# A change to a kernel

A Trainium2 kernel in Tile for eight cores. Each change is traced through the code before it is run; then its result is given, and at the end why.

## The inputs

From the reference program:

~~~python
D_MODEL = 1024
BATCH = 1
SEQ = 512
DEPTH = 1
CHUNK = 64
HEAD_DIM = 64
Q_BLOCK = 128
A_HEADS = 4
A_QK = A_HEADS * 2 * HEAD_DIM
A_WIDTH = A_HEADS * 2 * HEAD_DIM
B_HEADS = 8
B_KV_HEADS = 2
B_WINDOW_CHUNKS = 2
B_WIDTH = B_HEADS * HEAD_DIM
B_KV = B_KV_HEADS * HEAD_DIM
C_HEADS = 8
C_LEFT_CHUNKS = 8
C_WIDTH = C_HEADS * HEAD_DIM
C_MAX_REL = 256
C_REL_SIZE = C_MAX_REL + CHUNK
T5_BUCKETS = 32
T5_MAX_DIST = 128
D_FF = 2816
CONV_W = 3
N_BRANCHES = 3
EPS = 1e-6
NEG_INF = -1e30
IN_SIZES = [A_QK, A_QK, A_WIDTH, B_WIDTH, B_KV, B_KV, C_WIDTH, C_WIDTH, C_WIDTH]
IN_COLS = sum(IN_SIZES)
SPLIT_POINTS = [int(v) for v in np.cumsum(IN_SIZES)[:-1]]
kernel_name = "hybrid_gated_streaming_encoder"
_drawn_inputs = setup_float32
def setup_float32(seed: int = 0) -> dict:
    key = jax.random.key(0)
    ks = jax.random.split(key, 24)
    def nrm(k, shape, scale):
        return jax.random.normal(k, shape, jnp.float32) * scale
    return {
        'x': nrm(ks[0], (BATCH, SEQ, D_MODEL), 1.0),
        'w_in': nrm(ks[1], (DEPTH, D_MODEL, IN_COLS), D_MODEL ** -0.5),
        'lambda_q1': nrm(ks[2], (DEPTH, HEAD_DIM), 0.1),
        'lambda_k1': nrm(ks[3], (DEPTH, HEAD_DIM), 0.1),
        'lambda_q2': nrm(ks[4], (DEPTH, HEAD_DIM), 0.1),
        'lambda_k2': nrm(ks[5], (DEPTH, HEAD_DIM), 0.1),
        'subln_g': 1.0 + nrm(ks[6], (DEPTH, 2 * HEAD_DIM), 0.02),
        't5_table': nrm(ks[7], (T5_BUCKETS, A_HEADS + B_HEADS), 0.5),
        'sinks': nrm(ks[8], (DEPTH, B_HEADS), 0.5),
        'c_rel_table': nrm(ks[9], (DEPTH, C_REL_SIZE, C_HEADS), 0.5),
        'w_proj_a': nrm(ks[10], (DEPTH, A_WIDTH, D_MODEL), A_WIDTH ** -0.5),
        'w_proj_b': nrm(ks[11], (DEPTH, B_WIDTH, D_MODEL), B_WIDTH ** -0.5),
        'w_proj_c': nrm(ks[12], (DEPTH, C_WIDTH, D_MODEL), C_WIDTH ** -0.5),
        'w_gate': nrm(ks[13], (DEPTH, D_MODEL, N_BRANCHES * D_MODEL), D_MODEL ** -0.5),
        'b_gate': nrm(ks[14], (DEPTH, N_BRANCHES * D_MODEL), 0.1),
        'w_out': nrm(ks[15], (DEPTH, D_MODEL, D_MODEL), D_MODEL ** -0.5),
        'g_pre_mix': 1.0 + nrm(ks[16], (DEPTH, D_MODEL), 0.02),
        'g_post_mix': 1.0 + nrm(ks[17], (DEPTH, D_MODEL), 0.02),
        'g_pre_ffn': 1.0 + nrm(ks[18], (DEPTH, D_MODEL), 0.02),
        'g_post_ffn': 1.0 + nrm(ks[19], (DEPTH, D_MODEL), 0.02),
        'w_ffn_up': nrm(ks[20], (DEPTH, D_MODEL, 2 * D_FF), D_MODEL ** -0.5),
        'conv_w': nrm(ks[21], (DEPTH, CONV_W, 2 * D_FF), CONV_W ** -0.5),
        'conv_b': nrm(ks[22], (DEPTH, 2 * D_FF), 0.02),
        'w_ffn_down': nrm(ks[23], (DEPTH, D_FF, D_MODEL), D_FF ** -0.5),
    }
def setup_float32(seed=0):
    import zlib
    import numpy as np
    out = dict(_drawn_inputs(seed))
    spreads = {}
    factors = {'subln_g': 3.289,
     'sinks': 64.0,
     'g_post_mix': 3.477,
     'g_pre_ffn': 3.493,
     'g_post_ffn': 17.39,
     'conv_b': 3.564}
    for name, (base, spread) in spreads.items():
        noise = np.random.default_rng([zlib.crc32(name.encode()), seed]).standard_normal(out[name].shape)
        drawn = base * np.exp(spread * noise) if base else spread * noise
        out[name] = __import__('jax').numpy.asarray(drawn.astype(out[name].dtype))
    for name, factor in factors.items():
        out[name] = (out[name] * factor).astype(out[name].dtype)
    return out
def setup_inputs():
    return {k: jnp.asarray(v).astype(jnp.bfloat16) for k, v in setup_float32(0).items()}
~~~

## The kernel

This version passes the check below. Parts that the changes do not touch are left out, as marked.

~~~python
import numpy as np
import ml_dtypes
import concourse.bass as bass
from concourse import mybir
BF = mybir.dt.bfloat16
F32 = mybir.dt.float32
AF = mybir.ActivationFunctionType
OP = mybir.AluOpType
GROUPS = [list(range(8))]
NEG = -1e30
def input_shard_spec():
    return {"w_ffn_down": (None, ("core_a", "core_b", "hbm"), None)}
def _consts():
    ident = np.eye(128, dtype=np.float32)
    anti = ident[::-1].copy()
    p = np.arange(128)
    quarter = (p[:, None] % 32 == p[None, :] % 32).astype(np.float32) / 1024.0
    mats = np.concatenate([ident, anti, quarter], axis=1).astype(ml_dtypes.bfloat16)
    rel = np.arange(640) - 511
    n = np.abs(rel)
    large = 8 + sum((n >= b).astype(np.int64) for b in (12, 16, 23, 32, 46, 64, 91))
    bucket = np.where(rel > 0, 16, 0) + np.where(n < 8, n, large)
# ... lines 23 to 43 left out
def kernel(tc, ins, outs):
# ... lines 45 to 59 left out
    ):
        def keep(name, shape, dt=BF, tag=None):
            return kp.tile(shape, dt, name=name, tag=tag or name)
        def bank():
            return pp.tile([128, 512], F32, name="bank", tag="bank")
        def tbank():
            return pp.tile([128, 1024], BF, name="tbank", tag="bank")
        xt = [keep(f"xt{h}", [128, 2, 1024], tag=f"xd{h}") for h in range(2)]
        mats = keep("mats", [128, 384])
        ident, anti, quart_b = mats[:, 0:128], mats[:, 128:256], mats[:, 256:384]
# ... lines 70 to 76 left out
        t5 = keep("t5", [32, 9])
        btab = keep("btab", [64, 1792])
        crel = keep("crel", [64, 5, 2])
        sel = keep("sel", [128, 4, 128])
        lamr = keep("lamr", [128, 4, 64])
# ... lines 82 to 98 left out
        wd = keep("wd", [128, 3, 1024])
        def conv_loads():
            for g in range(2):
                s0 = pg * 352 + 2816 * g
                r0 = 12 * g
                for j in range(3):
                    nc.gpsimd.dma_start(
                        crows[r0 + 2 * j : r0 + 2 * j + 2, :],
                        cw[j, bass.ds(s0, 256)].rearrange("(m c) -> m c", c=128),
                    )
                nc.gpsimd.dma_start(crows[r0 + 6 : r0 + 9, 0:96], cw[:, bass.ds(s0 + 256, 96)])
                nc.gpsimd.dma_start(
                    crows[r0 + 9 : r0 + 11, :], cb[0, bass.ds(s0, 256)].rearrange("(m c) -> m c", c=128)
                )
                nc.gpsimd.dma_start(crows[r0 + 11 : r0 + 12, 0:96], cb[:, bass.ds(s0 + 256, 96)])
        def load_cols(dst, src, start, n):
            nc.sync.dma_start(dst, src[:, bass.ds(start, n)].rearrange("(k p) c -> p k c", p=128))
        def first_loads():
            nc.vector.memset(warm[:], 0.0)
            nc.vector.memset(ones[:], 1.0)
            nc.vector.memset(crows[:], 0.0)
            nc.gpsimd.memset(nhalf[:], -0.5)
            for a in range(2):
                nc.sync.dma_start(xt[0][:, a, :], x[128 * a : 128 * a + 128, :])
            nc.scalar.dma_start(grow1[:], ins["g_pre_mix"][:, :])
            nc.scalar.dma_start(mats[:], mats_d[:, :])
            nc.scalar.dma_start(
                btab[:], onehot_d[bass.ds(pa // 4, 1), :].rearrange("o (p c) -> (o p) c", p=64)
            )
            nc.gpsimd.dma_start(
                crel[:], ins["c_rel_table"][0][:, bass.ds(pg % 4 * 2, 2)].rearrange("(j p) h -> p j h", p=64)
            )
            nc.gpsimd.dma_start(t5[:], ins["t5_table"][:, bass.ds(pg % 4, 9)])
            load_cols(wq[:], w_in, base, 128)
            load_cols(wk[:], w_in, base + 512, 128)
            nc.sync.dma_start(xt[1][:], x[256:512, :].rearrange("(a p) d -> p a d", p=128))
        def qkb_loads():
            load_cols(wqkb[:, :, 0:64], w_in, ps * 64 + 1536, 64)
            load_cols(wqkb[:, :, 64:128], w_in, (ps // 4) * 64 + 2048, 64)
        def lam_loads():
            nc.gpsimd.dma_start(sel[:], sel_d[bass.ds(pg, 1), :].to_broadcast([128, 512]))
            nc.gpsimd.dma_start(sink_b[:], ins["sinks"][0:1, bass.ds(pg, 1)].to_broadcast([128, 1]))
            nc.gpsimd.dma_start(
                rows[0:3, :], ins["b_gate"][0].rearrange("(b c) -> b c", c=1024)[:, bass.ds(pg * 128, 128)]
            )
            nc.gpsimd.dma_start(rows[3:4, :], ins["subln_g"][:, :])
            for j, nm in enumerate(("lambda_q1", "lambda_k1", "lambda_q2", "lambda_k2")):
                nc.gpsimd.dma_start(lamr[:, j, :], ins[nm][0:1, :].to_broadcast([128, 64]))
        def second_loads():
            load_cols(wv[:, :, 0:128], w_in, base + 1024, 128)
            load_cols(wv[:, :, 128:192], w_in, (ps // 4) * 64 + 2176, 64)
            for b in range(3):
                load_cols(wg[:, :, b, :], w_gate, ps * 128 + 1024 * b, 128)
            for dst, nm, rowp in ((wpb, "w_proj_b", 64), (wpa, "w_proj_a", 128), (wpc, "w_proj_c", 128)):
                nc.sync.dma_start(
                    dst[:], ins[nm][0][:, bass.ds(ps * 128, 128)].rearrange("(k p) c -> p k c", p=rowp)
                )
            nc.sync.dma_start(expand[:], expand_d[:, :].rearrange("r (g p) -> r g p", g=3))
            for j, nm in enumerate(("g_post_mix", "g_pre_ffn", "g_post_ffn")):
                nc.sync.dma_start(grow_in[4 * j : 4 * j + 4, :], ins[nm][0].rearrange("(q c) -> q c", c=256))
            nc.sync.dma_start(wo[:], ins["w_out"][0].rearrange("(k p) c -> p k c", p=128))
            for h in range(2):
                xsrc = x[bass.ds(ps * 16 + 256 * h, 16), :]
                nc.sync.dma_start(
                    xn[h][:],
                    bass.AP(xsrc.tensor, xsrc.offset, [[128 * 1024, 2], [1024, 16], [1, 1024]]),
                )
            for g in range(2):
                load_cols(wu[:, :, 352 * g : 352 * g + 352], ins["w_ffn_up"][0], ps * 352 + 2816 * g, 352)
            nc.sync.dma_start(wd[:, 0:2, :], ins["w_ffn_down"][0][0:256, :].rearrange("(m p) c -> p m c", p=128))
            nc.sync.dma_start(wd[0:96, 2, :], ins["w_ffn_down"][0][256:352, :])
        grow = {nm: keep("row_" + nm, [128, 256]) for nm in ("g_post_mix", "g_pre_ffn", "g_post_ffn")}
        def expand_rows():
            for j, nm in enumerate(("g_post_mix", "g_pre_ffn", "g_post_ffn")):
                pb = bank()
                nc.tensor.matmul(pb[:, 0:256], expand[:, j, :], grow_in[:], start=True, stop=True)
                nc.scalar.activation(grow[nm][:], pb[:, 0:256], AF.Copy, scale=0.5 if j == 0 else 1.0)
# ... lines 176 to 190 left out
        hs = [[keep(f"hs{g}{m}", [128, 514]) for m in range(3)] for g in range(2)]
        def late_consts():
            nc.vector.tensor_copy(quart[:], quart_b)
            for g in range(2):
                for m in range(3):
                    nc.gpsimd.memset(hs[g][m][:, 0:2], 0.0)
        def rsqrt(dst, src, eps):
            if eps:
                nc.vector.tensor_scalar(dst, src, eps, None, OP.add)
            nc.gpsimd.tensor_tensor(dst, dst, nhalf[:, 0 : dst.shape[-1]], OP.pow)
        def run(*gens):
            live = list(gens)
            while live:
                for g in list(live):
                    try:
                        next(g)
                    except StopIteration:
                        live.remove(g)
        def warm_up(n):
            pb = bank()
            for _ in range(n):
                nc.tensor.matmul(pb[:, :], warm[:, 0:128], warm[:], start=True, stop=True)
        ut = [keep(f"ut{h}", [128, 8, 256]) for h in range(2)]
        xss = {}
        xgs = {}
        def g_bcast():
            for j in range(2):
                pb = bank()
                nc.tensor.matmul(pb[:], ones[:], grow1[:, 512 * j : 512 * j + 512], start=True, stop=True)
                nc.vector.tensor_copy(grow_b[:, 512 * j : 512 * j + 512], pb[:])
        def x_stats(h):
            ss = wp.tile([128, 2], F32, name="xss")
            for a in range(2):
                ja = wp.tile([128, 1024], BF, name="junka", tag="pt")
                nc.scalar.activation(ja[:], xt[h][:, a, :], AF.Square, scale=1.0 / 32.0, accum_out=ss[:, a : a + 1])
                nc.gpsimd.tensor_scalar(ss[:, a : a + 1], ss[:, a : a + 1], 1e-6, None, OP.add)
                nc.gpsimd.tensor_tensor(ss[:, a : a + 1], ss[:, a : a + 1], nhalf[:, 0:1], OP.pow)
            xss[h] = ss
        def x_g(h):
            xgs[h] = []
            for a in range(2):
                nc.vector.tensor_tensor(xt[h][:, a, :], xt[h][:, a, :], grow_b[:], OP.mult)
        xs_t = {}
        def x_scale(h):
            for a in range(2):
                xs = wp.tile([128, 1024], BF, name="xs")
                nc.vector.tensor_scalar(xs[:], xt[h][:, a, :], xss[h][:, a : a + 1], None, OP.mult)
                xs_t[h, a] = xs
        def prep_x(h):
            for a in range(2):
                xs = xs_t[h, a]
                tb = tbank()
                for k in range(8):
                    nc.tensor.transpose(tb[:, 128 * k : 128 * k + 128], xs[:, 128 * k : 128 * k + 128], ident)
                sl = slice(128 * a, 128 * a + 128)
                tv = tb[:].rearrange("p (k t) -> p k t", k=8)
                nc.vector.tensor_copy(ut[h][:, 0:4, sl], tv[:, 0:4, :])
                nc.scalar.copy(ut[h][:, 4:8, sl], tv[:, 4:8, :])
                yield
        m_ac = [keep(f"m_ac{m}", [128, 512], BF) for m in range(2)]
        m_b = keep("m_b", [128, 256], BF)
        gall = keep("gall", [1, 1664], tag="wd")
        hank = keep("hank", [128, 1280])
        def bias_a():
            eye = btab[:, 1024:1088]
            mm = nc.tensor.matmul
            for m in range(2):
                lo, hi = bank(), bank()
                c = lambda j: crel[:, j, m : m + 1]
                mm(lo[0:1, :], t5[:, 0:1], btab[0:32, 0:512], start=True, stop=False)
                mm(lo[0:1, 0:255], c(0), btab[:, 1088:1343], start=False, stop=False)
                for j in range(4):
                    mm(lo[0:1, 255 + 64 * j : 319 + 64 * j], c(j), eye, start=False, stop=False)
                mm(lo[0:1, 511:512], c(4), eye[:, 0:1], start=False, stop=True)
                mm(hi[0:1, 0:128], t5[:, 0:1], btab[0:32, 512:640], start=True, stop=False)
                mm(hi[0:1, 0:63], c(4), eye[:, 1:64], start=False, stop=False)
                mm(hi[0:1, 63:128], c(4), btab[:, 1343:1408], start=False, stop=True)
                if m == 0:
                    mm(hi[0:1, 128:512], t5[:, 4:5], btab[0:32, 640:1024], start=True, stop=False)
                    mm(hi[0:1, 128:512], t5[:, 8:9], btab[0:32, 1408:1792], start=False, stop=True)
                nc.vector.tensor_copy(gall[:, 640 * m : 640 * m + 512], lo[0:1, :])
                nc.scalar.copy(gall[:, 640 * m + 512 : 640 * m + 640], hi[0:1, 0:128])
                if m == 0:
                    nc.scalar.copy(gall[:, 1280:1664], hi[0:1, 128:512])
                yield
        def bias_b(ms):
            for m in ms:
                n = 512 if m < 2 else 256
                src = gall[:, 640 * m : 640 * m + 128]
                src = bass.AP(src.tensor, src.offset, [list(src.ap[0]), [1, 128], [1, n]])
                nc.sync.dma_start(hank[:, 512 * m : 512 * m + n], src)
        def bias_c(m):
            n = 512 if m < 2 else 256
            pb = bank()
            nc.tensor.matmul(pb[:, 0:n], anti, hank[:, 512 * m : 512 * m + n], start=True, stop=True)
            dst = m_ac[m] if m < 2 else m_b
            (nc.vector.tensor_copy if m == 0 else nc.scalar.copy)(dst[:], pb[:, 0:n])
            if m < 2:
                nc.vector.memset(m_ac[m][0:64, 448:512], NEG)
            else:
                nc.vector.memset(m_b[0:64, 0:64], NEG)
                nc.vector.memset(m_b[0:64, 192:256], NEG)
                nc.vector.memset(m_b[64:128, 0:128], NEG)
# ... lines 294 to 296 left out
        kb = keep("kb", [64, 512])
        v0 = keep("v0", [128, 4, 128])
        v1 = keep("v1", [128, 4, 128])
        vb = keep("vb", [128, 4, 64])
        a1 = keep("a1", [128, 128])
        gcol = keep("gcol", [128, 1], F32)
        def lam_prep():
            nc.vector.tensor_copy(sel_f[:, 0:1], sel[:, 2, 0:1])
            nc.vector.tensor_copy(sel_f[:, 1:2], sel[:, 3, 0:1])
            nc.vector.tensor_copy(sink_f[:], sink_b[:])
            dots = keep("dots", [128, 2], F32)
            junk = keep("lamjunk", [128, 64], F32)
            for j in range(2):
                nc.vector.tensor_tensor_reduce(
                    junk[:], lamr[:, 2 * j, :], lamr[:, 2 * j + 1, :], 1.0, 0.0, OP.mult, OP.add, dots[:, j : j + 1]
                )
            ee = keep("lamexp", [128, 2], F32)
            nc.scalar.activation(ee[:], dots[:], AF.Exp)
            lam = keep("lam", [128, 1], F32)
            nc.vector.tensor_tensor(lam[:], ee[:, 0:1], ee[:, 1:2], OP.subtract)
            nc.vector.tensor_scalar(lam[:], lam[:], 0.2, None, OP.add)
            nc.vector.tensor_scalar(lam[:], lam[:], is_a, is_c, OP.mult, OP.add)
            nc.vector.tensor_scalar(a1[:], sel[:, 1, :], lam[:], None, OP.mult)
        def col_prep():
            tp = tbank()
            nc.tensor.transpose(tp[:, 0:4], rows[:], ident[0:4, 0:4])
            nc.vector.tensor_copy(cols[:], tp[:, 0:4])
            nc.vector.tensor_scalar(gcol[:], cols[:, 3:4], 0.8, is_a, OP.mult, OP.mult)
            nc.vector.tensor_scalar(gcol[:], gcol[:], is_c, None, OP.add)
            nc.vector.tensor_scalar(cols[:, 0:3], cols[:, 0:3], 0.5, None, OP.mult)
        def conv_prep():
            tp = tbank()
            nc.tensor.transpose(tp[:, 0:24], crows[:], ident[0:24, 0:24])
            nc.vector.tensor_copy(ccol[:], tp[:, 0:24])
            for m in range(3):
                for j in range(3):
                    c = 2 * j + m if m < 2 else 6 + j
                    nc.gpsimd.tensor_scalar(diag[:, m, j, :], ident, ccol[:, c : c + 1], None, OP.mult)
        def in_qk(h):
            sl = slice(256 * h, 256 * h + 256)
            for wt, kind in ((wq, "q"), (wk, "k"), (wqkb, "b")):
                pb = bank()
                for k in range(8):
                    nc.tensor.matmul(pb[:, 0:256], wt[:, k, :], ut[h][:, k, :], start=k == 0, stop=k == 7)
                if kind == "q":
                    nc.scalar.activation(qt[:, sl], pb[:, 0:256], AF.Copy, scale=0.125)
                elif kind == "k":
                    nc.vector.tensor_copy(kt[:, sl], pb[:, 0:256])
                else:
                    nc.scalar.activation(qb[:, sl], pb[0:64, 0:256], AF.Copy, scale=0.125)
                    nc.vector.tensor_copy(kb[:, sl], pb[64:128, 0:256])
                yield
        def in_v(h):
            for a in range(2):
                t = 2 * h + a
                pb = bank()
                for k in range(8):
                    nc.tensor.matmul(
                        pb[:, 0:192], ut[h][:, k, 128 * a : 128 * a + 128], wv[:, k, :], start=k == 0, stop=k == 7
                    )
                nc.vector.tensor_tensor(v0[:, t, :], pb[:, 0:128], sel[:, 0, :], OP.mult)
                nc.vector.tensor_tensor(v1[:, t, :], pb[:, 0:128], a1[:], OP.mult)
                nc.scalar.copy(vb[:, t, :], pb[:, 128:192])
                yield
        ysa = [keep(f"ysa{h}", [128, 256]) for h in range(2)]
        ysb = [keep(f"ysb{h}", [64, 256]) for h in range(2)]
        att = [{}, {}]
        def spans(t):
            n = 128 * (t + 1)
            nb = 128 if t == 0 else 256
            return [(0, n), (512, n), (1024, nb)], 128 * t + 128 - nb
        def att_start(h):
            st = att[h]
            st["mx"] = wp.tile([128, 6], F32, name="mx")
            st["ng"] = wp.tile([128, 6], F32, name="ng")
            st["sm"] = wp.tile([128, 8], F32, name="sm")
            st["rc"] = wp.tile([128, 6], F32, name="rc")
            st["sp"] = [wp.tile([128, 1280], F32, name="sp") for _ in range(2)]
            st["pr"] = [wp.tile([128, 1280], BF, name="pr") for _ in range(2)]
            st["pt"] = [None, None]
        def score(h, a, m):
            st = att[h]
            t = 2 * h + a
            q0 = 128 * t
            sps, kb0 = spans(t)
            o, w = sps[m]
            sb = bank()
            if m < 2:
                r = slice(64 * m, 64 * m + 64)
                nc.tensor.matmul(sb[:, 0:w], qt[r, q0 : q0 + 128], kt[r, 0:w], start=True, stop=True)
                bias = m_ac[m][:, 512 - w : 512]
                init = -3.0e38
            else:
                nc.tensor.matmul(sb[:, 0:w], qb[:, q0 : q0 + 128], kb[:, kb0 : kb0 + w], start=True, stop=True)
                bias = m_b[:, 256 - w : 256]
                init = sink_f[:]
            c = 3 * a + m
            nc.vector.tensor_tensor_reduce(
                st["sp"][a][:, o : o + w], sb[:, 0:w], bias, 1.0, init, OP.add, OP.max, st["mx"][:, c : c + 1]
            )
            nc.vector.tensor_scalar(st["ng"][:, c : c + 1], st["mx"][:, c : c + 1], -1.0, None, OP.mult)
        def expo(h, a, m):
            st = att[h]
            sm = st["sm"]
            c = 3 * a + m
            o, w = spans(2 * h + a)[0][m]
            nc.scalar.activation(
                st["pr"][a][:, o : o + w],
                st["sp"][a][:, o : o + w],
                AF.Exp,
                bias=st["ng"][:, c : c + 1],
                accum_out=sm[:, c : c + 1],
            )
            if m == 2:
                nc.scalar.activation(sm[:, 6 + a : 7 + a], sink_f[:], AF.Exp, bias=st["ng"][:, c : c + 1])
# ... lines 412 to 419 left out
        def p_trans(h, a, m, eng):
            st = att[h]
            t = 2 * h + a
            if st["pt"][a] is None:
                st["pt"][a] = wp.tile([128, 10, 128], BF, name="pt", tag="pt")
# ... lines 425 to 433 left out
            (nc.scalar.copy if eng else nc.vector.tensor_copy)(st["pt"][a][:, 4 * m : 4 * m + n, :], src)
        def p_v(h):
            st = att[h]
            ys = wp.tile([128, 2, 128], F32, name="ys")
            yn = wp.tile([128, 2, 192], BF, name="yn")
            ss = wp.tile([128, 2], F32, name="yss")
            junk = wp.tile([128, 128], F32, name="yj")
            for a in range(2):
                t = 2 * h + a
                nk = t + 1
                nj = 1 if t == 0 else 2
                kb0 = spans(t)[1] // 128
                pt = st["pt"][a]
                rc = st["rc"]
                ob = bank()
                for m, vt in ((0, v0), (1, v1)):
                    for j in range(nk):
                        nc.tensor.matmul(
                            ob[:, 128 * m : 128 * m + 128],
                            pt[:, 4 * m + j, :],
                            vt[:, j, :],
                            start=j == 0,
                            stop=j == nk - 1,
                        )
                for j in range(nj):
                    nc.tensor.matmul(
                        ob[:, 256:320], pt[:, 8 + j, :], vb[:, kb0 + j, :], start=j == 0, stop=j == nj - 1
                    )
                nc.vector.tensor_scalar(ys[:, a, :], ob[:, 0:128], rc[:, 3 * a : 3 * a + 1], None, OP.mult)
                nc.vector.scalar_tensor_tensor(
                    ys[:, a, :], ob[:, 128:256], rc[:, 3 * a + 1 : 3 * a + 2], ys[:, a, :], OP.mult, OP.add
                )
                nc.scalar.activation(yn[:, a, 128:192], ob[:, 256:320], AF.Copy, scale=rc[:, 3 * a + 2 : 3 * a + 3])
                nc.vector.tensor_tensor_reduce(
                    junk[:], ys[:, a, :], ys[:, a, :], 1.0 / 128.0, 1e-5, OP.mult, OP.add, ss[:, a : a + 1]
                )
                yield
            rsqrt(ss[:], ss[:], None)
            st["yn"] = yn
            yield
            nc.vector.tensor_scalar(ss[:], ss[:], is_a, is_c, OP.mult, OP.add)
            for a in range(2):
                nc.vector.tensor_scalar(yn[:, a, 0:128], ys[:, a, :], ss[:, a : a + 1], None, OP.mult)
            st["yn"] = yn
        def y_out(h):
            yn = att[h]["yn"]
            tb = tbank()
            for a in range(2):
                nc.tensor.transpose(tb[0:64, 256 + 128 * a : 384 + 128 * a], yn[:, a, 128:192], ident)
            for a in range(2):
                nc.tensor.transpose(tb[:, 128 * a : 128 * a + 128], yn[:, a, 0:128], ident)
            nc.scalar.copy(ysb[h][:], tb[0:64, 256:512])
            nc.vector.tensor_scalar(ysa[h][:], tb[:, 0:256], gcol[:], None, OP.mult)
        th = [keep(f"th{h}", [128, 3, 256], F32, tag=("btab", "hank")[h]) for h in range(2)]
        def gates(h):
            for b in (1, 0, 2):
                pb = bank()
                for k in range(8):
                    nc.tensor.matmul(pb[:, 0:256], wg[:, k, b, :], ut[h][:, k, :], start=k == 0, stop=k == 7)
                nc.scalar.activation(th[h][:, b, :], pb[:, 0:256], AF.Tanh, scale=0.5, bias=cols[:, b : b + 1])
                yield
        mixs = [keep(f"mixs{h}", [128, 256]) for h in range(2)]
        def proj_mix(h):
            parts = {}
            for b, wt, rhs, nk, o in ((1, wpb, ybr, 8, 0), (0, wpa, yac, 4, 0), (2, wpc, yac, 4, 4)):
                pb = bank()
                for k in range(nk):
                    nc.tensor.matmul(pb[:, 0:256], wt[:, k, :], rhs[h][:, o + k, :], start=k == 0, stop=k == nk - 1)
                pm = wp.tile([128, 256], F32, name=f"pm{b}")
                nc.vector.scalar_tensor_tensor(pm[:], th[h][:, b, :], 1.0, pb[:, 0:256], OP.add, OP.mult)
                parts[b] = pm
                if b == 0:
                    nc.gpsimd.tensor_tensor(parts[1][:], parts[0][:], parts[1][:], OP.add)
                yield
            nat = lambda ap: ap.rearrange("p (a s i) -> p a s i", a=2, s=8)
            nc.vector.tensor_tensor(
                mixs[h][:].rearrange("p (s a i) -> p a s i", a=2, s=8), nat(parts[1][:]), nat(parts[2][:]), OP.add
            )
# ... lines 512 to 515 left out
        def res_stats(h):
            pb = bank()
            for q in range(4):
                nc.tensor.matmul(
                    pb[32 * q : 32 * q + 32, 0:256],
                    ident[0:32, 0:32],
                    xn[h][:, 256 * q : 256 * q + 256],
                    start=True,
                    stop=True,
                    tile_position=(0, 32 * q),
                )
            nc.vector.tensor_copy(xr[h][:], pb[:, 0:256])
            junk = wp.tile([128, 256], BF, name="qj")
            nc.scalar.activation(junk[:], xr[h][:], AF.Square, accum_out=stat[h][:, 3:4])
            nc.gpsimd.tensor_tensor(xrg[h][:], xr[h][:], grow["g_pre_ffn"][:], OP.mult)
        def out_norm(h):
            zb = bank()
            for r in range(8):
                for q in range(4):
                    nc.tensor.matmul(
                        zb[32 * q : 32 * q + 32, 0:256],
                        mixr[h][:, r, :],
                        wo[:, r, 256 * q : 256 * q + 256],
                        start=r == 0,
                        stop=r == 7,
                        tile_position=(0, 32 * q),
                    )
            st = stat[h]
            j0 = wp.tile([128, 256], BF, name="qj")
            zg = wp.tile([128, 256], F32, name="zg")
            nc.vector.tensor_tensor(zg[:], zb[:, 0:256], grow["g_post_mix"][:], OP.mult)
            nc.scalar.activation(j0[:], zb[:, 0:256], AF.Square, scale=0.5, accum_out=st[:, 0:1])
            j1 = wp.tile([128, 256], BF, name="qk")
            nc.scalar.activation(j1[:], zg[:], AF.Square, accum_out=st[:, 1:2])
            j2 = wp.tile([128, 256], BF, name="ql")
            nc.vector.tensor_tensor_reduce(j2[:], zg[:], xr[h][:], 2.0, 0.0, OP.mult, OP.add, st[:, 2:3])
            zgg = wp.tile([128, 256], F32, name="zgg")
            nc.vector.tensor_tensor(zgg[:], zg[:], grow["g_pre_ffn"][:], OP.mult)
            yield
            pb = bank()
            nc.tensor.matmul(pb[:, 0:4], quart[:], st[:], start=True, stop=True)
            sm = wp.tile([128, 4], F32, name="osm")
            nc.vector.tensor_scalar(sm[:], pb[:, 0:4], 1e-6, None, OP.add)
            rs = wp.tile([128, 2], F32, name="ors")
            nc.gpsimd.tensor_tensor(rs[:, 0:1], sm[:, 0:1], nhalf[:, 0:1], OP.pow)
            t1 = wp.tile([128, 1], F32, name="ot")
            nc.vector.tensor_scalar(t1[:], pb[:, 1:2], rs[:, 0:1], pb[:, 2:3], OP.mult, OP.add)
            nc.vector.tensor_scalar(t1[:], t1[:], rs[:, 0:1], sm[:, 3:4], OP.mult, OP.add)
            nc.gpsimd.tensor_tensor(rs[:, 1:2], t1[:], nhalf[:, 0:1], OP.pow)
            nc.vector.scalar_tensor_tensor(zgg[:], zgg[:], rs[:, 0:1], xrg[h][:], OP.mult, OP.add)
            u = wp.tile([128, 256], BF, name="u2")
            nc.vector.tensor_scalar(u[:], zgg[:], rs[:, 1:2], None, OP.mult)
            nc.vector.scalar_tensor_tensor(hres[h][:], zg[:], rs[:, 0:1], xr[h][:], OP.mult, OP.add)
            yield
            tb = tbank()
            for j in range(2):
                nc.tensor.transpose(tb[:, 128 * j : 128 * j + 128], u[:, 128 * j : 128 * j + 128], ident)
            nc.vector.tensor_copy(
                u2s[h][:].rearrange("p (q j t) -> p j q t", q=4, j=2),
                tb[:, 0:256].rearrange("p (j q t) -> p j q t", j=2, q=4),
            )
        act = [[keep(f"act{h}{m}", [128, 256]) for m in range(3)] for h in range(2)]
        msz = (128, 128, 96)
        def ffn_up(h):
            rhs = u2r[h][:].rearrange("p r (k a i) -> p k a r i", k=8, a=2)
            c0 = 256 * h
            for m in range(3):
                n = msz[m]
                for g in range(2):
                    pb = bank()
                    o = 352 * g + 128 * m
                    for k in range(8):
                        nc.tensor.matmul(
                            pb[0:n, 0:256].rearrange("p (a r i) -> p a r i", a=2, r=8),
                            wu[:, k, o : o + n],
                            rhs[:, k],
                            start=k == 0,
                            stop=k == 7,
                        )
                    r0 = 12 * g
                    if m < 2:
                        tap = [ccol[0:n, r0 + 2 * j + m : r0 + 2 * j + m + 1] for j in range(3)]
                        bia = ccol[0:n, r0 + 9 + m : r0 + 10 + m]
                    else:
                        tap = [ccol[0:n, r0 + 6 + j : r0 + 7 + j] for j in range(3)]
                        bia = ccol[0:n, r0 + 11 : r0 + 12]
                    hh = hs[g][m]
                    nc.scalar.copy(hh[0:n, c0 + 2 : c0 + 258], pb[0:n, 0:256])
                    if g == 0:
                        gbia = bia
                    else:
                        acc = wp.tile([128, 256], F32, name="cv1")
                        nc.scalar.activation(acc[0:n, :], pb[0:n, 0:256], AF.Identity, scale=tap[2], bias=bia)
                        for j in (1, 0):
                            nc.vector.scalar_tensor_tensor(
                                acc[0:n, :], hh[0:n, c0 + j : c0 + j + 256], tap[j], acc[0:n, :], OP.mult, OP.add
                            )
                    yield
                pb = bank()
                for j in range(3):
                    nc.tensor.matmul(
                        pb[0:n, 0:256],
                        diag[0:n, m, j, 0:n],
                        hs[0][m][0:n, c0 + j : c0 + j + 256],
                        start=j == 0,
                        stop=j == 2,
                    )
                ge = wp.tile([128, 256], F32, name="ge")
                nc.scalar.activation(ge[0:n, :], pb[0:n, 0:256], AF.Gelu_apprx_tanh, bias=gbia)
                nc.vector.tensor_tensor(act[h][m][0:n, :], ge[0:n, :], acc[0:n, :], OP.mult)
                yield
        dns = [None, None]
        def ffn_down(h):
            dns[h] = keep(f"dns{h}", [128, 4, 2, 256], tag=f"xd{h}")
            for a in range(2):
                for c in range(2):
                    pb = bank()
                    for m in range(3):
                        nc.tensor.matmul(
                            pb[:, :],
                            act[h][m][0 : msz[m], 128 * a : 128 * a + 128],
                            wd[0 : msz[m], m, 512 * c : 512 * c + 512],
                            start=m == 0,
                            stop=m == 2,
                        )
                    dst = dns[h][:, 2 * c : 2 * c + 2, a, :]
                    src = pb[:].rearrange("p (q f) -> p q f", q=2)
                    if c == 0:
                        nc.vector.tensor_copy(dst, src)
                    else:
                        nc.scalar.copy(dst, src)
                yield
        ofin = [keep(f"ofin{h}", [128, 256]) for h in range(2)]
        def final(h):
            zb = bank()
            for r in range(8):
                nc.tensor.matmul(zb[:, 0:256], ident, dnr[h][:, r, :], start=r == 0, stop=r == 7)
            junk = wp.tile([128, 256], BF, name="qj")
            ss = wp.tile([128, 1], F32, name="fss")
            nc.scalar.activation(junk[:], zb[:, 0:256], AF.Square, accum_out=ss[:])
            zg = wp.tile([128, 256], F32, name="zg")
            nc.vector.tensor_tensor(zg[:], zb[:, 0:256], grow["g_post_ffn"][:], OP.mult)
            pb = bank()
            nc.tensor.matmul(pb[:, 0:1], quart[:], ss[:], start=True, stop=True)
            rs = wp.tile([128, 1], F32, name="frs")
            nc.vector.tensor_scalar(rs[:], pb[:, 0:1], 1e-6, None, OP.add)
            nc.gpsimd.tensor_tensor(rs[:], rs[:], nhalf[:, 0:1], OP.pow)
            nc.vector.scalar_tensor_tensor(ofin[h][:], zg[:], rs[:], hres[h][:], OP.mult, OP.add)
        def store(h):
            for a in range(2):
                r0 = 256 * h + 128 * a
                (nc.sync, nc.scalar)[a].dma_start(
                    out[r0 : r0 + 128, :].rearrange("p (q c) -> p q c", q=4),
                    fin[h][:].rearrange("p (q a) c -> p q a c", a=2)[:, :, a, :],
                )
        with (
            tc.collective(replica_groups=GROUPS, shared_outs=shared, sems=12) as cc,
            tc.manual_schedule(),
        ):
            sems = list(cc.sems)
            def send(dst, src, **how):
                s = sems.pop(0)
                inc = cc.remote_dma_broadcast_einops(dst, src, remote_sem=s, **how)
                cc.wait_inc(s, inc, acquire=[dst])
            def send_y(h):
                send(ybr[h][:], ysb[h][:], repeat="R p f -> S p R f")
                send(yac[h][:], ysa[h][:], repeat="R p f -> S p R f")
            def send_mix(h):
                send(mixr[h][:], mixs[h][:], rearrange="R p (S f) -> S p R f")
            def send_u2(h):
                send(u2r[h][:], u2s[h][:], repeat="R p f -> S p R f")
            def send_dn(h):
                send(
                    dnr[h][:],
                    dns[h][:].rearrange("p q a c -> p (q a) c"),
                    rearrange="R (S i) b c -> S (b i) R c",
                )
            def send_fin(h):
                send(fin[h][:], ofin[h][:], repeat="R (b i) c -> S (R i) b c", sizes={"b": 8})
            first_loads()
            warm_up(7)
            g_bcast()
            warm_up(5)
            x_stats(0)
            x_g(0)
            x_scale(0)
            qkb_loads()
            ba = bias_a()
            px = prep_x(0)
            next(ba)
            bias_b((0,))
            next(px)
            next(ba)
            bias_b((1, 2))
            next(px)
            warm_up(3)
            lam_loads()
            second_loads()
            qk = in_qk(0)
            next(qk)
            x_g(1)
            x_stats(1)
            conv_loads()
            next(qk)
            lam_prep()
            x_scale(1)
            run(qk)
            warm_up(3)
            for m in range(3):
                bias_c(m)
            att_start(0)
            px = prep_x(1)
            score(0, 0, 0)
            score(0, 0, 1)
            expo(0, 0, 0)
            next(px)
            score(0, 1, 0)
            score(0, 1, 1)
            expo(0, 0, 1)
            next(px)
            expo(0, 1, 0)
            score(0, 0, 2)
            score(0, 1, 2)
            expo(0, 1, 1)
            col_prep()
            warm_up(4)
            expo(0, 0, 2)
            expo(0, 1, 2)
            v = in_v(0)
            p_trans(0, 0, 0, 0)
            p_trans(0, 0, 1, 1)
            next(v)
            p_trans(0, 1, 0, 0)
            p_trans(0, 1, 1, 1)
            run(v)
            p_trans(0, 0, 2, 0)
            p_trans(0, 1, 2, 1)
            recips(0)
            qk = in_qk(1)
            next(qk)
            pv = p_v(0)
            next(pv)
            next(pv)
            next(qk)
            run(qk)
            late_consts()
            att_start(1)
            g0 = gates(0)
            next(g0)
            score(1, 0, 0)
            next(pv)
            score(1, 0, 1)
            run(pv)
            score(1, 0, 2)
            expo(1, 0, 0)
            next(g0)
            expo(1, 0, 1)
            expo(1, 0, 2)
            y_out(0)
            send_y(0)
            v = in_v(1)
            next(v)
            score(1, 1, 0)
            score(1, 1, 1)
            score(1, 1, 2)
            run(v)
            run(g0)
            expo(1, 1, 0)
            expo(1, 1, 1)
            expo(1, 1, 2)
            for m in range(3):
                p_trans(1, 0, m, m % 2)
            pm0 = proj_mix(0)
            next(pm0)
            next(pm0)
            for m in range(3):
                p_trans(1, 1, m, m % 2)
            recips(1)
            run(pm0)
            send_mix(0)
            pv = p_v(1)
            next(pv)
            next(pv)
            g1 = gates(1)
            next(g1)
            run(pv)
            next(g1)
            y_out(1)
            send_y(1)
            run(g1)
            expand_rows()
            conv_prep()
            res_stats(0)
            on0 = out_norm(0)
            next(on0)
            res_stats(1)
            pm1 = proj_mix(1)
            next(pm1)
            next(on0)
            next(pm1)
            next(pm1)
            run(on0)
            send_u2(0)
            run(pm1)
            send_mix(1)
            warm_up(6)
            on1 = out_norm(1)
            next(on1)
            up0 = ffn_up(0)
            next(up0)
            next(up0)
            next(on1)
            next(up0)
            next(up0)
            run(on1)
            send_u2(1)
            run(up0)
            run(ffn_down(0))
            send_dn(0)
            up1 = ffn_up(1)
            for _ in range(7):
                next(up1)
            final(0)
            send_fin(0)
            store(0)
            run(up1)
            run(ffn_down(1))
            send_dn(1)
            warm_up(8)
            final(1)
            send_fin(1)
            store(1)
~~~

## The check

Each version is built for the chip and then run in the instruction-level simulator with its race detector on. The run must end, and the outputs must be finite and agree with the reference within bounds. A version can fail by a data race, a semaphore race, a deadlock, NaN or inf, wrong values, a read of memory that it has not written, or a refusal by the build. The simulator fills memory that was never written with NaN and refuses most reads of bytes that still belong to an earlier tile. Tile gives a tile its slot at its first write; tiles of one tag take their slots in the order in which the code first writes them, while other ready work may be reordered; a deadlock over slots is found when the kernel is built.

## Change 1, to the kernel above

~~~diff
--- before.py
+++ after.py
@@ -135,15 +135,16 @@
         def qkb_loads():
             load_cols(wqkb[:, :, 0:64], w_in, ps * 64 + 1536, 64)
             load_cols(wqkb[:, :, 64:128], w_in, (ps // 4) * 64 + 2048, 64)
-        def lam_loads():
+        def sel_loads():
             nc.gpsimd.dma_start(sel[:], sel_d[bass.ds(pg, 1), :].to_broadcast([128, 512]))
             nc.gpsimd.dma_start(sink_b[:], ins["sinks"][0:1, bass.ds(pg, 1)].to_broadcast([128, 1]))
+        def lam_loads():
+            for j, nm in enumerate(("lambda_q1", "lambda_k1", "lambda_q2", "lambda_k2")):
+                nc.gpsimd.dma_start(lamr[:, j, :], ins[nm][0:1, :].to_broadcast([128, 64]))
             nc.gpsimd.dma_start(
                 rows[0:3, :], ins["b_gate"][0].rearrange("(b c) -> b c", c=1024)[:, bass.ds(pg * 128, 128)]
             )
             nc.gpsimd.dma_start(rows[3:4, :], ins["subln_g"][:, :])
-            for j, nm in enumerate(("lambda_q1", "lambda_k1", "lambda_q2", "lambda_k2")):
-                nc.gpsimd.dma_start(lamr[:, j, :], ins[nm][0:1, :].to_broadcast([128, 64]))
         def second_loads():
             load_cols(wv[:, :, 0:128], w_in, base + 1024, 128)
             load_cols(wv[:, :, 128:192], w_in, (ps // 4) * 64 + 2176, 64)
@@ -239,44 +240,45 @@
         def prep_x(h):
             for a in range(2):
                 xs = xs_t[h, a]
-                tb = tbank()
-                for k in range(8):
-                    nc.tensor.transpose(tb[:, 128 * k : 128 * k + 128], xs[:, 128 * k : 128 * k + 128], ident)
                 sl = slice(128 * a, 128 * a + 128)
-                tv = tb[:].rearrange("p (k t) -> p k t", k=8)
-                nc.vector.tensor_copy(ut[h][:, 0:4, sl], tv[:, 0:4, :])
-                nc.scalar.copy(ut[h][:, 4:8, sl], tv[:, 4:8, :])
+                for g in range(2):
+                    tb = tbank()
+                    for k in range(4):
+                        nc.tensor.transpose(
+                            tb[:, 128 * k : 128 * k + 128], xs[:, 512 * g + 128 * k : 512 * g + 128 * k + 128], ident
+                        )
+                    dst = ut[h][:, 4 * g : 4 * g + 4, sl]
+                    src = tb[:, 0:512].rearrange("p (k t) -> p k t", k=4)
+                    (nc.scalar.copy if g == 0 else nc.vector.tensor_copy)(dst, src)
                 yield
         m_ac = [keep(f"m_ac{m}", [128, 512], BF) for m in range(2)]
         m_b = keep("m_b", [128, 256], BF)
-        gall = keep("gall", [1, 1664], tag="wd")
+        gall = keep("gall", [2, 640], tag="wd")
+        gall_b = keep("gall_b", [1, 384])
         hank = keep("hank", [128, 1280])
         def bias_a():
             eye = btab[:, 1024:1088]
             mm = nc.tensor.matmul
-            for m in range(2):
-                lo, hi = bank(), bank()
-                c = lambda j: crel[:, j, m : m + 1]
-                mm(lo[0:1, :], t5[:, 0:1], btab[0:32, 0:512], start=True, stop=False)
-                mm(lo[0:1, 0:255], c(0), btab[:, 1088:1343], start=False, stop=False)
-                for j in range(4):
-                    mm(lo[0:1, 255 + 64 * j : 319 + 64 * j], c(j), eye, start=False, stop=False)
-                mm(lo[0:1, 511:512], c(4), eye[:, 0:1], start=False, stop=True)
-                mm(hi[0:1, 0:128], t5[:, 0:1], btab[0:32, 512:640], start=True, stop=False)
-                mm(hi[0:1, 0:63], c(4), eye[:, 1:64], start=False, stop=False)
-                mm(hi[0:1, 63:128], c(4), btab[:, 1343:1408], start=False, stop=True)
-                if m == 0:
-                    mm(hi[0:1, 128:512], t5[:, 4:5], btab[0:32, 640:1024], start=True, stop=False)
-                    mm(hi[0:1, 128:512], t5[:, 8:9], btab[0:32, 1408:1792], start=False, stop=True)
-                nc.vector.tensor_copy(gall[:, 640 * m : 640 * m + 512], lo[0:1, :])
-                nc.scalar.copy(gall[:, 640 * m + 512 : 640 * m + 640], hi[0:1, 0:128])
-                if m == 0:
-                    nc.scalar.copy(gall[:, 1280:1664], hi[0:1, 128:512])
-                yield
-        def bias_b(ms):
-            for m in ms:
+            lo, hi, hb = bank(), bank(), bank()
+            c = lambda j: crel[:, j, :]
+            ta = t5[:, 0:1].to_broadcast([32, 2])
+            mm(lo[0:2, :], ta, btab[0:32, 0:512], start=True, stop=False)
+            mm(lo[0:2, 0:255], c(0), btab[:, 1088:1343], start=False, stop=False)
+            for j in range(4):
+                mm(lo[0:2, 255 + 64 * j : 319 + 64 * j], c(j), eye, start=False, stop=False)
+            mm(lo[0:2, 511:512], c(4), eye[:, 0:1], start=False, stop=True)
+            mm(hi[0:2, 0:128], ta, btab[0:32, 512:640], start=True, stop=False)
+            mm(hi[0:2, 0:63], c(4), eye[:, 1:64], start=False, stop=False)
+            mm(hi[0:2, 63:128], c(4), btab[:, 1343:1408], start=False, stop=True)
+            mm(hb[0:1, 0:384], t5[:, 4:5], btab[0:32, 640:1024], start=True, stop=False)
+            mm(hb[0:1, 0:384], t5[:, 8:9], btab[0:32, 1408:1792], start=False, stop=True)
+            nc.scalar.copy(gall[:, 512:640], hi[0:2, 0:128])
+            nc.vector.tensor_copy(gall[:, 0:512], lo[0:2, :])
+            nc.scalar.copy(gall_b[:], hb[0:1, 0:384])
+        def bias_b():
+            for m in range(3):
                 n = 512 if m < 2 else 256
-                src = gall[:, 640 * m : 640 * m + 128]
+                src = gall[m : m + 1, 0:128] if m < 2 else gall_b[:, 0:128]
                 src = bass.AP(src.tensor, src.offset, [list(src.ap[0]), [1, 128], [1, n]])
                 nc.sync.dma_start(hank[:, 512 * m : 512 * m + n], src)
         def bias_c(m):
@@ -328,6 +330,7 @@
             tp = tbank()
             nc.tensor.transpose(tp[:, 0:24], crows[:], ident[0:24, 0:24])
             nc.vector.tensor_copy(ccol[:], tp[:, 0:24])
+        def diag_prep():
             for m in range(3):
                 for j in range(3):
                     c = 2 * j + m if m < 2 else 6 + j
@@ -356,7 +359,7 @@
                     )
                 nc.vector.tensor_tensor(v0[:, t, :], pb[:, 0:128], sel[:, 0, :], OP.mult)
                 nc.vector.tensor_tensor(v1[:, t, :], pb[:, 0:128], a1[:], OP.mult)
-                nc.scalar.copy(vb[:, t, :], pb[:, 128:192])
+                nc.vector.tensor_copy(vb[:, t, :], pb[:, 128:192])
                 yield
         ysa = [keep(f"ysa{h}", [128, 256]) for h in range(2)]
         ysb = [keep(f"ysb{h}", [64, 256]) for h in range(2)]
@@ -455,15 +458,16 @@
                             start=j == 0,
                             stop=j == nk - 1,
                         )
+                ob2 = bank()
                 for j in range(nj):
                     nc.tensor.matmul(
-                        ob[:, 256:320], pt[:, 8 + j, :], vb[:, kb0 + j, :], start=j == 0, stop=j == nj - 1
+                        ob2[:, 0:64], pt[:, 8 + j, :], vb[:, kb0 + j, :], start=j == 0, stop=j == nj - 1
                     )
                 nc.vector.tensor_scalar(ys[:, a, :], ob[:, 0:128], rc[:, 3 * a : 3 * a + 1], None, OP.mult)
                 nc.vector.scalar_tensor_tensor(
                     ys[:, a, :], ob[:, 128:256], rc[:, 3 * a + 1 : 3 * a + 2], ys[:, a, :], OP.mult, OP.add
                 )
-                nc.scalar.activation(yn[:, a, 128:192], ob[:, 256:320], AF.Copy, scale=rc[:, 3 * a + 2 : 3 * a + 3])
+                nc.scalar.activation(yn[:, a, 128:192], ob2[:, 0:64], AF.Copy, scale=rc[:, 3 * a + 2 : 3 * a + 3])
                 nc.vector.tensor_tensor_reduce(
                     junk[:], ys[:, a, :], ys[:, a, :], 1.0 / 128.0, 1e-5, OP.mult, OP.add, ss[:, a : a + 1]
                 )
@@ -479,10 +483,11 @@
             yn = att[h]["yn"]
             tb = tbank()
             for a in range(2):
-                nc.tensor.transpose(tb[0:64, 256 + 128 * a : 384 + 128 * a], yn[:, a, 128:192], ident)
+                nc.tensor.transpose(tb[0:64, 128 * a : 128 * a + 128], yn[:, a, 128:192], ident)
+            nc.scalar.copy(ysb[h][:], tb[0:64, 0:256])
+            tb = tbank()
             for a in range(2):
                 nc.tensor.transpose(tb[:, 128 * a : 128 * a + 128], yn[:, a, 0:128], ident)
-            nc.scalar.copy(ysb[h][:], tb[0:64, 256:512])
             nc.vector.tensor_scalar(ysa[h][:], tb[:, 0:256], gcol[:], None, OP.mult)
         th = [keep(f"th{h}", [128, 3, 256], F32, tag=("btab", "hank")[h]) for h in range(2)]
         def gates(h):
@@ -581,7 +586,7 @@
             c0 = 256 * h
             for m in range(3):
                 n = msz[m]
-                for g in range(2):
+                for g in (1, 0):
                     pb = bank()
                     o = 352 * g + 128 * m
                     for k in range(8):
@@ -664,7 +669,7 @@
         def store(h):
             for a in range(2):
                 r0 = 256 * h + 128 * a
-                (nc.sync, nc.scalar)[a].dma_start(
+                nc.sync.dma_start(
                     out[r0 : r0 + 128, :].rearrange("p (q c) -> p q c", q=4),
                     fin[h][:].rearrange("p (q a) c -> p q a c", a=2)[:, :, a, :],
                 )
@@ -695,32 +700,27 @@
             first_loads()
             warm_up(7)
             g_bcast()
-            warm_up(5)
+            warm_up(6)
             x_stats(0)
             x_g(0)
             x_scale(0)
+            sel_loads()
             qkb_loads()
-            ba = bias_a()
             px = prep_x(0)
-            next(ba)
-            bias_b((0,))
             next(px)
-            next(ba)
-            bias_b((1, 2))
             next(px)
-            warm_up(3)
-            lam_loads()
+            bias_a()
+            bias_b()
             second_loads()
             qk = in_qk(0)
-            next(qk)
             x_g(1)
             x_stats(1)
+            lam_loads()
             conv_loads()
             next(qk)
-            lam_prep()
+            next(qk)
             x_scale(1)
             run(qk)
-            warm_up(3)
             for m in range(3):
                 bias_c(m)
             att_start(0)
@@ -737,7 +737,7 @@
             score(0, 0, 2)
             score(0, 1, 2)
             expo(0, 1, 1)
-            col_prep()
+            lam_prep()
             warm_up(4)
             expo(0, 0, 2)
             expo(0, 1, 2)
@@ -757,32 +757,33 @@
             next(pv)
             next(pv)
             next(qk)
+            next(pv)
+            late_consts()
+            col_prep()
             run(qk)
-            late_consts()
+            run(pv)
             att_start(1)
             g0 = gates(0)
+            y_out(0)
+            send_y(0)
+            score(1, 0, 0)
+            score(1, 0, 1)
+            score(1, 0, 2)
             next(g0)
-            score(1, 0, 0)
-            next(pv)
-            score(1, 0, 1)
-            run(pv)
-            score(1, 0, 2)
             expo(1, 0, 0)
-            next(g0)
             expo(1, 0, 1)
             expo(1, 0, 2)
-            y_out(0)
-            send_y(0)
-            v = in_v(1)
-            next(v)
             score(1, 1, 0)
             score(1, 1, 1)
             score(1, 1, 2)
-            run(v)
-            run(g0)
+            next(g0)
             expo(1, 1, 0)
             expo(1, 1, 1)
             expo(1, 1, 2)
+            run(in_v(1))
+            run(g0)
+            conv_prep()
+            diag_prep()
             for m in range(3):
                 p_trans(1, 0, m, m % 2)
             pm0 = proj_mix(0)
@@ -804,14 +805,13 @@
             send_y(1)
             run(g1)
             expand_rows()
-            conv_prep()
             res_stats(0)
             on0 = out_norm(0)
             next(on0)
             res_stats(1)
             pm1 = proj_mix(1)
+            next(on0)
             next(pm1)
-            next(on0)
             next(pm1)
             next(pm1)
             run(on0)
@@ -822,14 +822,14 @@
             on1 = out_norm(1)
             next(on1)
             up0 = ffn_up(0)
+            next(on1)
             next(up0)
-            next(up0)
-            next(on1)
             next(up0)
             next(up0)
             run(on1)
             send_u2(1)
             run(up0)
+            warm_up(4)
             run(ffn_down(0))
             send_dn(0)
             up1 = ffn_up(1)
@@ -839,6 +839,7 @@
             send_fin(0)
             store(0)
             run(up1)
+            warm_up(4)
             run(ffn_down(1))
             send_dn(1)
             warm_up(8)
~~~

### Trace

1. Hunks in the diff's order.
- `lam_loads` is split: `sel_loads` fills `sel` and `sink_b`; `lam_loads` keeps `lamr` and `rows`.
- `prep_x`: two half-filled `tbank()` tiles per `a` in place of one; the copy engines change sides.
- `gall` becomes [2, 640] on tag "wd", and `gall_b` [1, 384] is new; `bias_a` is one pass with M=2 and three banks; `bias_b` takes no argument.
- `conv_prep` is split, giving `diag_prep`.
- `in_v` copies `vb` on VectorE.
- `p_v` takes a second bank `ob2`; `y_out` takes two tbanks.
- `ffn_up` runs `g in (1, 0)`.
- `store` issues both DMAs from sync.
- Main order: `sel_loads` early, biases after `prep_x(0)`, `lam_loads` after `x_stats(1)`, `lam_prep` moved to the old place of `col_prep`, `col_prep` moved into the `in_qk(1)` part, `send_y(0)` and `conv_prep` earlier, several warm-ups moved.

2. Loads. `sel_loads()` runs before `qkb_loads()`, and `lam_loads()` after `x_stats(1)`. Readers of `sel`, `sink_b` and `lamr` sit in `lam_prep` and `in_v`; `rows` is read in `col_prep`. Each of these calls comes after its load call in the new main order. Nothing is lost here.

3. `prep_x`. For g=0 the transposes read `xs` columns 0..511 and fill `tb[:, 0:512]`; the copy sends them to `ut[h][:, 0:4, sl]`. For g=1 they read columns 512..1023 and fill k 4..7. All of `ut` is covered. The four k slices of 128 match `rearrange(... k=4)`. It yields twice, and two `next(px)` calls follow.

4. `bias_a`. `c(j)` is `crel[:, j, :]`, [64, 2], and `ta` is a step-0 view [32, 2], so M=2. In `lo`, the start matmul covers columns 0..511 on partitions 0..1, and the later ones cover 0..254, 255..510 (four of 64) and 511. In `hi`, start covers 0..127, then 0..62 and 63..127. In `hb`, both write 0..383. Each group has its own bank, so does one group's start clear another's bits? The Trainium skill's PSUM page says `first_mm` clears the bank by the written quadrants only; three separate banks do not meet. The skill does not speak of a step-0 stationary operand; as an element step along the partition it fits the operand form.

5. `bias_b`. For m=0, `gall[0:1, 0:128]` expanded by [1,128],[1,512] reads up to element 127+511=638 of 640. For m=1 it is the same on partition 1. For m=2, `gall_b` reads to 127+255=382 of 384. All are written by `bias_a`. The repeated source is allowed for a DMA source. The `wd` tag is first written by `gall` and then by `wd` in `second_loads()`, which still follows `bias_b()`, so the slot order is kept. Dim 0 is one partition in both forms.

6. `p_v`. `ob2[:, 0:64]` holds the branch-b product and is read by the `yn` activation before the tile dies. `y_out` likewise reads `tb[0:64, 0:256]` after two transposes fill columns 0..255, then takes a fresh `tbank()`. Shapes agree with `ysb` [64, 256]. `vb` copied by VectorE from PSUM to SBUF is legal.

7. `ffn_up`. With g=1 first, `acc` is built from `hs[1][m]`, `tap` and `bia` of r0=12. Then g=0 sets `gbia` and `hs[0][m]`. The diag matmuls read `hs[0][m]` and the Gelu reads `gbia`; the g=1 bias does not leak into it. Still three yields per m, so nine; seven `next(up1)` then `run` stays valid.

8. Moved `lam_prep`. It is the only printed writer of `sink_f`: `nc.vector.tensor_copy(sink_f[:], sink_b[:])`, and of `sel_f`, `lam` and `a1`. Which calls read these before it now? The new order is `bias_c` x3, `att_start(0)`, `score(0,0,0)`, `score(0,0,1)`, `expo(0,0,0)`, `next(px)`, `score(0,1,0)`, `score(0,1,1)`, `expo(0,0,1)`, `next(px)`, `expo(0,1,0)`, `score(0,0,2)`, `score(0,1,2)`, `expo(0,1,1)`, `lam_prep()`.
- `score` with m=0 or 1 uses `init = -3.0e38`; no dependence.
- `score(0,0,2)` takes the else branch: `init = sink_f[:]`, and passes it to `tensor_tensor_reduce` as the start of the max. That read is traced before the copy into `sink_f`.
- `score(0,1,2)` does the same.

9. Could an earlier write exist? Before the change `lam_prep()` stood between the `next(qk)` calls, ahead of every score, and supplied `sink_f`. The diff deletes that call and `sel_loads` writes only `sink_b`, a different tile. The left-out ranges hold declarations around `sel_f` and `qt`; no printed line there writes `sink_f`, and a sink copy in `lam_prep` would then be redundant. Tile derives dependences from the traced order, so the later copy becomes a write after the read, not a source for it. The first read of `sink_f` therefore has no producer: the tile has not been first-written, so it has no filled slot.

10. Remaining moves.
- `expo(0,0,2)` reads `sink_f` after `lam_prep`; fine.
- `in_v(0)` reads `a1` after `lam_prep`; fine.
- `col_prep` reads `is_a` and `rows` after both, and precedes `next(g0)`, which reads `cols`, and `y_out(0)`, which reads `gcol`. The last part of `p_v(0)` reads `is_a` after `lam_prep` too.
- `late_consts` precedes the users of `quart` and `hs`.
- `conv_prep` and `diag_prep` precede `ffn_up`; `crows` is loaded earlier.
- The order of `send` calls stays y0, mix0, y1, u2 0, mix1 and onward, so semaphores pop in the same order; all y0 inputs are ready at `y_out(0)`.
- `store` on one queue writes disjoint rows.
- The removed `recips` lines are not shown; it runs after `lam_prep` either way.

11. Weighing. One fault was found, and it holds on every schedule: `score(0,0,2)` reads `sink_f` before `lam_prep` writes it. Its form may vary: a refused read of unwritten memory, or NaN carried through the max from the fill, or a build complaint about a tile without a slot. The read of memory never written is the direct statement of it and is met first. The forecast is a failure by such a read.

Verdict before the run: it reads memory that it has not written, or goes out of bounds (chance of passing: 4 in 100).

### Result

The version read memory that it had not written, or went out of bounds.

~~~text
concourse.bass_interp.WorkerFailure: Worker process crashed during simulation: 1 (exit code 1), 2 (exit code 1), 3 (exit code 1), 4 (exit code 1), 5 (exit code 1), 6 (exit code 1), 7 (exit code 1), 8 (exit code 1)
Worker 1 raised RuntimeError: Attempt to read data for sbuf tensor sink_f_157 (id: 54) accessed memory that's uninitialized
(The other workers' errors are in this exception's `raised`, and on stderr.)
~~~

## Trying a fix

Step 8 found this fault: `sink_f_157` in the message is the `sink_f` that `score(0, 0, 2)` takes as `init`, ahead of the moved `lam_prep()`. A repair can put that writer before the first score with m = 2; moving the one call two scores up also orders `score(0, 1, 2)`.

~~~diff
--- before.py
+++ after.py
@@ -735,8 +735,8 @@
             next(px)
             expo(0, 1, 0)
+            lam_prep()
             score(0, 0, 2)
             score(0, 1, 2)
             expo(0, 1, 1)
-            lam_prep()
             warm_up(4)
             expo(0, 0, 2)
~~~

Both scores with m = 2 now come after the copy into `sink_f`, and `lam_prep()` still follows `sel_loads()` and `lam_loads()`. `in_v(0)` and `col_prep()` stay behind it. No tile is added and the order within each tag is unchanged. The remaining risk is a second fault behind the stopped run, in the two-partition bias matmuls or the reordered sends; the trace steps on those parts make that unlikely. Chance of passing: 88 in 100.

The patched version passed the check.

The run confirms that `sink_f` is written in time and that no further fault stops the version in the simulator; the patched version was not run on a chip. The patch cures the fault. It gives up some of the later placement: the lambda arithmetic, which `in_v(0)` first needs, now also precedes both scores. The forecast's "reordered sends" is wrong: `send_y(0)` is issued earlier, but the sends keep their order.

## Why change 1 failed

The rule is Tile's: dependences follow the order in which the code issues accesses, so a write issued after a read cannot feed it. Before the change, the call ahead of `x_scale(1)` put the copy before all scores.

A chip could be harmed too (not run): the maximum would start from whatever bytes that memory held. Its negation in `ng` enters the exponentials and their sums, so a large stale value could ruin the softmax.

The trace in hindsight. The forecast was right, and by the real cause, which steps 8 and 9 decided.

Step 9 has two false details, neither of which bears on the verdict. Before the change `lam_prep()` stood after both printed `next(qk)` calls and before `x_scale(1)` and `run(qk)`, not between the `next(qk)` calls. `sel_loads` writes `sel` as well as `sink_b`, though not `sink_f`. The counts recount correctly: 638 of 640, 382 of 384, and nine yields in `ffn_up`.

Step 9 rested partly on left-out declarations, and step 10 on the hidden body of `recips`. The message settles step 9's doubt: nothing wrote `sink_f` before the read. It also settles step 11's open form in favour of a refused read. The pass of the patched version shows that build and simulator accept the remaining moves beside it, the step-0 `ta` operand among them; for the chip this settles nothing.

To carry over. When a function that writes tiles is moved later, list each tile it writes and find the first reader of each in the new call order, including operands passed as a reduce's initial value.
